# A change to a kernel

A Trainium2 kernel in Tile. Each change is traced through the code before it is run; then its result is given, and at the end why.

## The inputs

From the reference program:

~~~python
D_MODEL = 1024
BATCH = 1
SEQ = 512
DEPTH = 2
NSA_HEADS = 8
NSA_HEAD_DIM = 64
NSA_KV_HEADS = 2
NSA_GROUP = NSA_HEADS // NSA_KV_HEADS
NSA_WIDTH = NSA_HEADS * NSA_HEAD_DIM
KV_WIDTH = NSA_KV_HEADS * NSA_HEAD_DIM
CMP_LEN = 32
CMP_STRIDE = 16
CMP_HIDDEN = 256
SLC_LEN = 64
SLC_TOPN = 16
WINDOW = 512
Q_BLOCK = 128
RET_HEADS = 4
RET_HEAD_DIM = 128
RET_WIDTH = RET_HEADS * RET_HEAD_DIM
RET_CHUNK = 128
MEM_LEN = 256
MEM_HEADS = 4
MEM_HEAD_DIM = D_MODEL // MEM_HEADS
D_FF = 2816
EPS = 1e-6
NEG = -1e30
IN_SIZES = (NSA_WIDTH,
            KV_WIDTH, KV_WIDTH,
            KV_WIDTH, KV_WIDTH,
            KV_WIDTH, KV_WIDTH,
            NSA_HEADS * 3,
            RET_WIDTH, RET_WIDTH, RET_WIDTH, RET_WIDTH)
IN_WIDTH = sum(IN_SIZES)
IN_OFFSETS = tuple(int(o) for o in np.cumsum(IN_SIZES)[:-1])
kernel_name = "hymba_nsa_retention_macaron"
~~~

The reference program's inputs, by name, type and shape:

~~~text
x: float32 [1, 512, 1024]
mem: float32 [1, 256, 1024]
ffn1_pre_g: float32 [2, 1024]
ffn1_w_gate: float32 [2, 1024, 2816]
ffn1_w_up: float32 [2, 1024, 2816]
ffn1_w_down: float32 [2, 2816, 1024]
ffn1_post_g: float32 [2, 1024]
mix_pre_g: float32 [2, 1024]
w_in: float32 [2, 1024, 3352]
cmp_pe: float32 [2, 2, 32, 64]
cmp_w1: float32 [2, 2, 2048, 256]
cmp_w2: float32 [2, 2, 256, 64]
nsa_out_g: float32 [2, 512]
ret_gn_g: float32 [2, 512]
w_out: float32 [2, 1024, 1024]
mix_post_g: float32 [2, 1024]
xa_pre_g: float32 [2, 1024]
xa_mem_g: float32 [2, 1024]
xa_wq: float32 [2, 1024, 1024]
xa_wk: float32 [2, 1024, 1024]
xa_wv: float32 [2, 1024, 1024]
xa_wo: float32 [2, 1024, 1024]
xa_post_g: float32 [2, 1024]
ffn2_pre_g: float32 [2, 1024]
ffn2_w_gate: float32 [2, 1024, 2816]
ffn2_w_up: float32 [2, 1024, 2816]
ffn2_w_down: float32 [2, 2816, 1024]
ffn2_post_g: float32 [2, 1024]
~~~

## The kernel

This version passes the check below. Parts that the changes do not touch are left out, as marked.

~~~python
from contextlib import ExitStack
import numpy as np
import concourse.bass as bass
import concourse.tile as tile
from concourse import mybir
from concourse._compat import with_exitstack
F32 = mybir.dt.float32
F32R = mybir.dt.float32r
I32 = mybir.dt.int32
AF = mybir.ActivationFunctionType
ALU = mybir.AluOpType
AX = mybir.AxisListType
PSUM = bass.MemoryType.PSUM
P = 128
T = 512
NT = T // P
D = 1024
NC = D // P
DEPTH = 2
FF = 2816
NF = FF // P
NPAIR = NF // 2
PAIRS = tuple(tuple(range(j, min(j + 2, NPAIR))) for j in range(0, NPAIR, 2))
HALVES = (slice(0, T // 2), slice(T // 2, T))
MEM = 256
EPS = 1e-6
NEG = -1e30
H = 8
DH = 64
NCMP = 31
RH = 4
G_F1PRE, G_F1POST, G_MIXPRE, G_MIXPOST, G_XAPRE, G_XAMEM, G_XAPOST, G_F2PRE, G_F2POST = (8 * i for i in range(9))
G_NSA, G_RET, G_W2, G_PE = 72, 76, 80, 336
NSMALL = 400
C_ID, C_ALIBI, C_VALID, C_QS = 0, 128, 640, 641
NCONST = 645
FF_UNITS = {"ffn1": ("ffn1_gu", "ffn1_dn"), "ffn2": ("ffn2_gu", "ffn2_dn")}
@with_exitstack
def trunk(ctx: ExitStack, tc: tile.TileContext, a: dict, out: bass.AP):
    nc = tc.nc
    pe, act, dve, pool = nc.tensor, nc.scalar, nc.vector, nc.gpsimd
    cp = ctx.enter_context(tc.tile_pool(name="const", bufs=1))
    wp = ctx.enter_context(tc.tile_pool(name="wts", bufs=4))
    bp = ctx.enter_context(tc.tile_pool(name="work", bufs=1))
    sp = ctx.enter_context(tc.tile_pool(name="small", bufs=12))
    pp = ctx.enter_context(tc.tile_pool(name="psum", bufs=1, space=PSUM))
    slots = {"b": 18, "xs": 24, "h": 8, "kv": 6, "onsa": 1}
    def big(name, dt=F32, shape=(P, T), tag="b"):
        return bp.tile(list(shape), dt, name=name, tag=tag, bufs=slots[tag])
    def acc(name):
        return pp.tile([P, T], F32, name=name, tag="mm", bufs=4)
    def aux(name):
        return pp.tile([P, T], F32, name=name, tag="s", bufs=4)
    def tiny(name, n, dt=F32):
        return sp.tile([P, n], dt, name=name, tag="t%d" % n, bufs=4 if n > 8 else 16)
    small = [cp.tile([P, NSMALL], F32, name=f"small{l}") for l in range(DEPTH)]
    x = [cp.tile([P, T], F32, name=f"x{c}") for c in range(NC)]
    cst = cp.tile([P, NCONST], F32, name="cst")
# ... lines 59 to 61 left out
    def raw_unit(src, n):
        raw = wp.tile([P, 1024], F32, name="raw", tag="raw", bufs=6)[:, :n]
        nc.sync.dma_start(raw, src)
        return raw
    def split_unit(raw, n=1024):
        hi = wp.tile([P, 1024], F32R, name="whi", tag="whi", bufs=4)[:, :n]
        lo = wp.tile([P, 1024], F32R, name="wlo", tag="wlo", bufs=4)[:, :n]
        act.activation(hi, raw, AF.Copy)
        dve.tensor_tensor(lo, raw, hi.bitcast(F32), op=ALU.subtract)
        return hi, lo
    def unit(src, n):
        return split_unit(raw_unit(src, n), n)
    def pair_tile(name):
        t = wp.tile([P, 1024], F32, name=name, tag="raw", bufs=6)
        return [t[:, :T], t[:, T:]]
    nc.sync.dma_start(small[0], a["small"][0])
    for c in range(2):
        nc.sync.dma_start(x[c], a["xT"][c])
    first = {(0, 0): raw_unit(a["ffn1_gu"][0, 0, 0], 1024)}
    for c in (2, 3):
        nc.sync.dma_start(x[c], a["xT"][c])
    first[1, 0] = raw_unit(a["ffn1_gu"][0, 1, 0], 1024)
    for c in range(4, NC):
        nc.sync.dma_start(x[c], a["xT"][c])
    first[0, 1] = raw_unit(a["ffn1_gu"][0, 0, 1], 1024)
    nc.sync.dma_start(cst, a["consts"])
    nc.sync.dma_start(small[1], a["small"][1])
    half1, half2 = [], []
    for l in range(DEPTH):
        s = small[l]
        for g, lst in ((G_F1POST, half1), (G_F2POST, half2)):
            hg = cp.tile([P, NC], F32, name=f"hg{l}_{g}")
            dve.tensor_scalar(hg, s[:, g : g + NC], 0.5, None, op0=ALU.mult)
            lst.append(hg)
    def mm3(ps, ah, al, bh, bl, start, stop, more=False):
        pe.matmul(ps, ah, bh, start=start, stop=False, skip_group_check=more)
        pe.matmul(ps, ah, bl, start=False, stop=False, skip_group_check=more)
        pe.matmul(ps, al, bh, start=False, stop=stop, skip_group_check=more)
    def split(src, name, gain=None, tag="b"):
        hi = big(name + "h", F32R, tag=tag)
        lo = big(name + "l", F32R, tag=tag)
        if gain is None:
            act.activation(hi, src, AF.Copy)
            dve.tensor_tensor(lo, src, hi.bitcast(F32), op=ALU.subtract)
        else:
            act.activation(hi, src, AF.Copy, scale=gain)
            dve.scalar_tensor_tensor(lo, src, gain, hi.bitcast(F32), op0=ALU.mult, op1=ALU.subtract)
        return hi, lo
    def newton(v, n):
        i1 = tiny("rs_i", n, I32)
        dve.tensor_scalar(i1, v.bitcast(I32), 1, None, op0=ALU.logical_shift_right)
        y = tiny("rs_y", n)
        dve.tensor_scalar(y.bitcast(I32), i1, -1.0, 1597463007.0, op0=ALU.mult, op1=ALU.add)
        for _ in range(3):
            t = tiny("rs_t", n)
            dve.tensor_tensor(t, y, y, op=ALU.mult)
            t2 = tiny("rs_u", n)
            dve.scalar_tensor_tensor(t2, t, -0.5, v, op0=ALU.mult, op1=ALU.mult)
            y2 = tiny("rs_y", n)
            dve.scalar_tensor_tensor(y2, t2, 1.5, y, op0=ALU.add, op1=ALU.mult)
            y = y2
        return y
    def sumsq(acc_t, src, c, eng):
        if c == 0:
            n = src.shape[-1]
            acc_t = big("ssq")[:, :n]
            act.activation(acc_t, src, AF.Square)
            return acc_t
        sq = big("sq")[:, : acc_t.shape[-1]]
        act.activation(sq, src, AF.Square)
        eng.tensor_tensor(acc_t, acc_t, sq, op=ALU.add)
        return acc_t
    def rms_cols(ssq, n, width, cols=None):
        nt = width // P
        ps = aux("rms_ps")
        for j in range(nt):
            pe.transpose(ps[:, j * P : (j + 1) * P], ssq[:, j * P : (j + 1) * P], ident)
        t = tiny("rms_s", nt)
        dve.tensor_reduce(t, ps[:, :width].rearrange("p (j n) -> p j n", n=P), axis=AX.X, op=ALU.add)
        if cols is not None:
            dve.tensor_tensor(t, t, cols[1], op=ALU.mult)
        v = tiny("rms_v", nt)
        dve.tensor_scalar(v, t, 1.0 / n, EPS, op0=ALU.mult, op1=ALU.add)
        r = newton(v, nt)
        if cols is not None:
            dve.tensor_tensor(r, r, cols[0], op=ALU.mult)
        return r
    def row_bc(cols, nt):
        ps = aux("bc_ps")
        for j in range(nt):
            pe.transpose(ps[:, j * P : (j + 1) * P], cols[:, j : j + 1].to_broadcast([P, P]), ident)
        return ps[:, : nt * P]
    xs = []
    def split_x(c, gcols, ts_=slice(0, T)):
        if len(xs) == c:
            xs.append((big("xsh", F32R, tag="xs"), big("xsl", F32R, tag="xs")))
        hi, lo = xs[c][0][:, ts_], xs[c][1][:, ts_]
        g = gcols[:, c : c + 1]
        act.activation(hi, x[c][:, ts_], AF.Copy, scale=g)
        dve.scalar_tensor_tensor(lo, x[c][:, ts_], g, hi.bitcast(F32), op0=ALU.mult, op1=ALU.subtract)
    ops = {}
    def direct(c, g, ts_=slice(0, T)):
        k, top = c % 4, c < 4
        if ts_.start == 0:
            ops["x", c] = big("xg")
        xg = ops["x", c]
        act.activation(xg[:, ts_], x[c][:, ts_], AF.Copy, scale=g[:, c : c + 1])
        if top:
            if ts_.start == 0:
                if k % 2 == 0:
                    ops["t1", k // 2] = (big("x1h", F32R, tag="xs"), big("x1l", F32R, tag="xs"))
                u = slice(k % 2 * 256, k % 2 * 256 + 256)
                hi, lo = [t[:, u] for t in ops["t1", k // 2]]
                act.activation(hi, xg[:, :256], AF.Copy)
                dve.tensor_tensor(lo, xg[:, :256], hi.bitcast(F32), op=ALU.subtract)
                ops[1, k] = hi, lo
        else:
            if ts_.start == 0:
                ops["t3", k] = (big("x3h", F32R, tag="xs"), big("x3l", F32R, tag="xs"))
            hi, lo = [t[:, ts_] for t in ops["t3", k]]
            act.activation(hi, xg[:, ts_], AF.Copy)
            dve.tensor_tensor(lo, xg[:, ts_], hi.bitcast(F32), op=ALU.subtract)
            ops[3, k], ops[4, k] = [tuple(t[:, u] for t in ops["t3", k]) for u in HALVES]
    def combos():
        h7 = big("x7h", F32R, shape=(P, 4, T), tag="onsa")
        for k in range(4):
            top, bot = ops.pop(("x", k)), ops.pop(("x", k + 4))
            b = [top[:, HALVES[0]], top[:, HALVES[1]], bot[:, HALVES[0]], bot[:, HALVES[1]]]
            t5, t7 = big("xt"), big("xt")
            pool.tensor_tensor(t7[:, :256], b[3], b[1], op=ALU.subtract)
            dve.tensor_tensor(t5[:, :256], b[1], b[0], op=ALU.subtract)
            dve.tensor_tensor(t5[:, 256:], b[3], t5[:, :256], op=ALU.subtract)
            pool.tensor_tensor(t7[:, 256:], t5[:, 256:], b[2], op=ALU.subtract)
            for o, t, hi in ((5, t5, None), (7, t7, h7[:, k])):
                hi = big("x5h", F32R, tag="xs") if hi is None else hi
                lo = big("x5l", F32R, tag="xs")
                act.activation(hi, t, AF.Copy)
                dve.tensor_tensor(lo, t, hi.bitcast(F32), op=ALU.subtract)
                for u in range(2):
                    ops[o + u, k] = hi[:, HALVES[u]], lo[:, HALVES[u]]
    def follow(c, nxt, ts_=slice(0, T)):
        seven, g = nxt[:2]
        (direct if seven else split_x)(c, g, ts_)
        if seven and c == NC - 1 and ts_.stop == T:
            combos()
    def gcols(l, col):
        return small[l][:, col : col + NC]
    def prenorm():
        xh, xl = [h for h, _ in xs], [lo for _, lo in xs]
        xs.clear()
        return xh, xl, *prenorm_rows()
    def prenorm_rows():
        ssq, part = None, None
        for c in range(4):
            ssq = sumsq(ssq, x[c], c, pool)
        for c in range(4, NC):
            part = sumsq(part, x[c], c - 4, dve)
        dve.tensor_tensor(ssq, ssq, part, op=ALU.add)
        cols = rms_cols(ssq, D, T)
        ps = row_bc(cols, NT)
        bc = big("rstd_bc")
        act.activation(bc, ps, AF.Copy)
        return cols, bc
    def postnorm(y, ssq, gains, nxt, ts_=slice(0, T), cols=None):
        w = ts_.stop - ts_.start
        if ts_.start == 0 and len(nxt) == 3:
            nxt[2]()
        ps = row_bc(rms_cols(ssq[:, ts_], D, w, cols), w // P)
        for c in (0, 4, 1, 5, 2, 6, 3, 7) if nxt[0] else range(NC):
            t = big("yn")[:, :w]
            dve.scalar_tensor_tensor(t, y[c][:, ts_], gains[:, c : c + 1], ps, op0=ALU.mult, op1=ALU.mult)
            (dve if c == 0 else pool).tensor_tensor(x[c][:, ts_], x[c][:, ts_], t, op=ALU.add)
            follow(c, nxt, ts_)
    def out_proj(src, l, oh, ol):
        y, ssq = [], None
        for c in range(NC):
            wh, wl = unit(src[l, c], 1024)
            ps = acc("ps_o")
            for k in range(NC):
                s = slice(k * P, (k + 1) * P)
                mm3(ps, wh[:, s], wl[:, s], oh[k], ol[k], k == 0, k == NC - 1)
            ssq = sumsq(ssq, ps, c, dve if c == NC - 1 else pool)
            yc = big("y")
            dve.tensor_copy(yc, ps)
            y.append(yc)
        return y, ssq
    def out_halves(src, l, oh, ol, gains, nxt):
        y, ssq, w = [], None, {}
        for c in range(NC):
            wh, wl = unit(src[l, c], 1024)
            y.append(big("y"))
            if c >= NC - 2:
                w[c] = wh, wl
                continue
            ps = acc("ps_o")
            for k in range(NC):
                s = slice(k * P, (k + 1) * P)
                mm3(ps, wh[:, s], wl[:, s], oh[k], ol[k], k == 0, k == NC - 1)
            ssq = sumsq(ssq, ps, c, pool)
            dve.tensor_copy(y[c], ps)
        for ts_ in HALVES:
            for c in w:
                ps = acc("ps_o")[:, : T // 2]
                for k in range(NC):
                    s = slice(k * P, (k + 1) * P)
                    mm3(ps, w[c][0][:, s], w[c][1][:, s], oh[k][:, ts_], ol[k][:, ts_], k == 0, k == NC - 1)
                sq = big("sq")[:, : T // 2]
                act.activation(sq, ps, AF.Square)
                dve.tensor_tensor(ssq[:, ts_], ssq[:, ts_], sq, op=ALU.add)
                dve.tensor_copy(y[c][:, ts_], ps)
            postnorm(y, ssq, gains, nxt, ts_)
    class Pair:
        def __init__(self, src, j):
            self.src, self.j, self.w, self.r = src, j, {}, {}
        def load(self, q):
            k = self.j, q
            return first.pop(k) if k in first else raw_unit(self.src[self.j, q], 1024)
        def add(self, t, u):
            pool.tensor_tensor(t, t, u, op=ALU.add)
        def raw(self, n):
            if n == 1:
                self.a = self.load(0)
            elif n == 2:
                self.b = self.load(1)
            elif n == 7:
                self.c = self.load(2)
                self.add(self.a, self.c)
            elif n == 5:
                self.d = self.load(3)
                self.add(self.c, self.d)
                return self.c
            elif n == 6:
                self.add(self.a, self.d)
            elif n == 3:
                self.add(self.a, self.b)
            return self.b if n == 2 else self.d if n == 4 else self.a
        def weights(self, n):
            self.w[n] = split_unit(self.r.pop(n) if n in self.r else self.raw(n))
        def product(self, n, ps, o, start=True):
            if n not in self.w:
                self.weights(n)
            wh, wl = self.w.pop(n)
            for u in range(2):
                for k in range(4):
                    s = slice(u * 512 + k * P, u * 512 + (k + 1) * P)
                    xh, xl = ops[o, k]
                    mm3(ps[:, HALVES[u]], wh[:, s], wl[:, s], xh, xl, start and u == 0 and k == 0, u == 1 and k == 3, not start)
        def kept(self, ps):
            t = big("gk")
            act.activation(t, ps, AF.Copy)
            return t
        def p1(self):
            self.A = acc("ps_gu")
            self.product(1, self.A, 1)
            self.s1 = self.kept(self.A)
        def p2(self):
            self.product(2, self.A, 3, start=False)
        def p7(self):
            self.C = aux("ps_gc")
            self.product(7, self.C, 7)
            self.s7 = self.kept(self.C)
        def p5(self):
            self.B = acc("ps_gu")
            self.product(5, self.B, 5)
            self.s5 = self.kept(self.B)
        def p6(self):
            self.product(6, self.B, 6, start=False)
            self.e = big("ge")
            dve.tensor_tensor(self.e, self.B, self.s1, op=ALU.subtract)
            pool.tensor_tensor(self.s5, self.e, self.s5, op=ALU.subtract)
        def p4(self):
            self.product(4, self.C, 8, start=False)
            dve.tensor_tensor(self.s7, self.e, self.s7, op=ALU.subtract)
            dve.tensor_tensor(self.s5, self.s5, self.C, op=ALU.subtract)
        def p3(self):
            ps = acc("ps_gu")
            self.product(3, ps, 4)
            dve.tensor_tensor(self.e, ps, self.e, op=ALU.subtract)
        def swiglu(self, bc, hs):
            for q in ((self.A, self.e), (self.s5, self.s7)):
                g1, th = big("g1"), big("th")
                for ts_, t in zip(HALVES, q):
                    dve.tensor_tensor(g1[:, ts_], t[:, :256], bc[:, ts_], op=ALU.mult)
                act.activation(th, g1, AF.Tanh, scale=0.5)
                dve.scalar_tensor_tensor(g1, th, 1.0, g1, op0=ALU.add, op1=ALU.mult)
                for ts_, t in zip(HALVES, q):
                    dve.tensor_tensor(g1[:, ts_], g1[:, ts_], t[:, 256:], op=ALU.mult)
                hs.append(split(g1, "h", 0.5, tag="h"))
    warm = {}
    def ffn_first(l, which, filler=None):
        def run():
            if filler:
                filler()
            ps_ = warm[l, which] = [Pair(a[FF_UNITS[which][0]][l], j) for j in PAIRS[0]]
            for n in (1, 2):
                for p in ps_:
                    p.weights(n)
            ps_[0].r[7] = ps_[0].raw(7)
        return run
    def ffn(l, which, gains, nxt, prep=None):
        gu, dn = FF_UNITS[which]
        y, ssq = [None] * NC, None
        for gi, js in enumerate(PAIRS):
            if gi == 0:
                ps_ = warm.pop((l, which))
                for n in ("p1", "p2"):
                    for p in ps_:
                        getattr(p, n)()
                for n in ("p7", "p5"):
                    getattr(ps_[0], n)()
                cols, bc = prenorm_rows()
                sq = tiny("cols2", NT)
                dve.tensor_tensor(sq, cols, cols, op=ALU.mult)
            else:
                ps_ = [Pair(a[gu][l], j) for j in js]
            hs = []
            for p in ps_:
                for n in ("p1", "p7", "p5", "p2", "p6", "p4", "p3"):
                    if gi > 0 or n not in ("p1", "p2") and (p is ps_[1] or n not in ("p7", "p5")):
                        getattr(p, n)()
                p.swiglu(bc, hs)
            f0, n = 2 * js[0], len(hs)
            last = gi == len(PAIRS) - 1
            if prep and last:
                prep()
            per = 1024 // (n * P)
            parts = []
            def down():
                for c0 in range(0, NC, per):
                    raw = wp.tile([P, 1024], F32, name="raw", tag="raw", bufs=6)
                    nc.sync.dma_start(raw.rearrange("p (c n) -> p c n", c=per),
                                      a[dn][l, c0 : c0 + per, :, f0 * P : (f0 + n) * P].rearrange("c p n -> p c n"))
                    wh, wl = split_unit(raw)
                    for u in range(per):
                        yield c0 + u, [(wh[:, s], wl[:, s]) for s in
                                       (slice((u * n + k) * P, (u * n + k + 1) * P) for k in range(n))]
            if last and nxt is None:
                down_halves(list(down()), hs, y, gains, (cols, sq))
                return
            for c, w in down():
                ps = acc("ps_dn")
                for k in range(n):
                    mm3(ps, *w[k], *hs[k], k == 0, k == n - 1)
                if gi == 0:
                    y[c] = big("y")
                    act.activation(y[c], ps, AF.Copy)
                else:
                    dve.tensor_tensor(y[c], ps, y[c], op=ALU.add)
                if last:
                    ssq = sumsq(ssq, y[c], c, dve if c == NC - 1 else pool)
        postnorm(y, ssq, gains, nxt, cols=(cols, sq))
    def down_halves(w, hs, y, gains, cols):
        n = len(hs)
        for hf, ts_ in enumerate(HALVES):
            ssq = None
            for c, wc in w:
                ps = acc("ps_dn")[:, : T // 2]
                for k in range(n):
                    mm3(ps, *wc[k], hs[k][0][:, ts_], hs[k][1][:, ts_], k == 0, k == n - 1)
                dve.tensor_tensor(y[c][:, ts_], ps, y[c][:, ts_], op=ALU.add)
                ssq = sumsq(ssq, y[c][:, ts_], c, dve if c == NC - 1 else pool)
            ps = row_bc(rms_cols(ssq, D, T // 2, [t[:, 2 * hf : 2 * hf + 2] for t in cols]), NT // 2)
            for c in range(NC):
                t = big("yn")[:, : T // 2]
                dve.scalar_tensor_tensor(t, y[c][:, ts_], gains[:, c : c + 1], ps, op0=ALU.mult, op1=ALU.mult)
                (dve if c % 2 == 0 else pool).tensor_tensor(x[c][:, ts_], x[c][:, ts_], t, op=ALU.add)
                nc.sync.dma_start(out[c][:, ts_], x[c][:, ts_])
    mem_rows = {}
    kv = {}
    def mem_norm():
        ssq = None
        for c in range(NC):
            m = bp.tile([P, MEM], F32, name="memc", tag="mc", bufs=3)
            nc.scalar.dma_start(m, a["memT"][c])
            ssq = sumsq(ssq, m, c, pool)
        cols = rms_cols(ssq, D, MEM)
        ps = row_bc(cols, 2)
        bc = cp.tile([P, MEM], F32, name="mem_bc")
        act.activation(bc, ps, AF.Copy)
        keep = cp.tile([P, 2], F32, name="mem_cols")
        dve.tensor_copy(keep, cols)
        mem_rows["bc"], mem_rows["cols"] = bc, keep
    def mem_split(l):
        mh, ml = [], []
        for c in range(NC):
            m = bp.tile([P, MEM], F32, name="memc", tag="mc", bufs=3)
            nc.scalar.dma_start(m, a["memT"][c])
            hl = big("memg", F32R, tag="xs").rearrange("p (s m) -> p s m", s=2)
            g = small[l][:, G_XAMEM + c : G_XAMEM + c + 1]
            act.activation(hl[:, 0], m, AF.Copy, scale=g)
            dve.scalar_tensor_tensor(hl[:, 1], m, g, hl[:, 0].bitcast(F32), op0=ALU.mult, op1=ALU.subtract)
            mh.append(hl[:, 0])
            ml.append(hl[:, 1])
        kv["m", l] = (mh, ml)
    def mem_keys(l, c0, c1):
        mh, ml = kv["m", l]
        for c in range(c0, c1):
            wh, wl = unit(a["wk"][l, c], 1024)
            ps = acc("ps_mk")[:, :MEM]
            for k in range(NC):
                s = slice(k * P, (k + 1) * P)
                mm3(ps, wh[:, s], wl[:, s], mh[k], ml[k], k == 0, k == NC - 1)
            if c % 2 == 0:
                kv["k", l, c // 2] = big("mk", shape=(P, 2, MEM), tag="kv")
            dve.tensor_tensor(kv["k", l, c // 2][:, c % 2], ps, mem_rows["bc"], op=ALU.mult)
    def mem_values(l, half):
        mh, ml = kv["m", l]
        ps = [acc("ps_mv") for _ in range(2)]
        for kg in range(4):
            wh, wl = unit(a["wv"][l, half, kg], 1024)
            for kk in range(2):
                k = kg * 2 + kk
                s = slice(kk * 512, (kk + 1) * 512)
                for m in range(2):
                    ms = slice(m * P, (m + 1) * P)
                    mm3(ps[m], mh[k][:, ms], ml[k][:, ms], wh[:, s], wl[:, s], k == 0, k == NC - 1)
        for m in range(2):
            t = big("mv", tag="kv")
            act.activation(t, ps[m], AF.Copy, scale=mem_rows["cols"][:, m : m + 1])
            kv["v", l, m, half] = t
    def mixer(l, nxt, filler=None, prep=None):
# ... lines 483 to 485 left out
        xh, xl, cols, bc = prenorm()
        def fm(j):
            wh, wl = unit(a["win_fm"][l, j], 1024)
            ps = acc("ps_fm")
            for k in range(NC):
                s = slice(k * P, (k + 1) * P)
                mm3(ps, wh[:, s], wl[:, s], xh[k], xl[k], k == 0, k == NC - 1)
            return ps
        def fm_plain(j, name, tag="b"):
            t = big(name, tag=tag)
            dve.tensor_tensor(t, fm(j), bc, op=ALU.mult)
            return t
        def tm(src, n, per):
            ps = [acc("ps_tm") for _ in range(NT)]
            for k0 in range(0, NC, per):
                kn = min(per, NC - k0)
                wh, wl = unit(src[:, k0 * n : (k0 + kn) * n], kn * n)
                for kk in range(kn):
                    k = k0 + kk
                    s = slice(kk * n, (kk + 1) * n)
                    for i in range(NT):
                        ts_ = slice(i * P, (i + 1) * P)
                        mm3(ps[i][:, :n], xh[k][:, ts_], xl[k][:, ts_], wh[:, s], wl[:, s], k == 0, k == NC - 1)
            return ps
        kb = sp.tile([P, 4, 64], F32, name="kb", tag="kb", bufs=1)
# ... lines 511 to 526 left out
        def compress(v, f, ph, u0, u1):
            for u in range(u0, u1):
                w1 = raw_unit(a["cmp_w1"][l, v][:, u * 1024 : (u + 1) * 1024], 1024)
                for q4 in range(4):
                    lp = u * 4 + q4
                    rhs = f[lp // 8][:, lp % 8].rearrange("p g n -> p (g n)")
                    for hc in range(2):
                        pe.matmul(ph[hc], w1[:, q4 * 256 + hc * P : q4 * 256 + (hc + 1) * P], rhs,
                                  start=lp == 0, stop=lp == 15)
        def hidden(ph):
            hid = big("hid")[:, :128].rearrange("p (c g n) -> p c g n", c=2, g=2)
            th = big("hth")[:, :128].rearrange("p (c g n) -> p c g n", c=2, g=2)
            for hc in range(2):
                p3 = ph[hc].rearrange("p (g n) -> p g n", g=2)
                act.activation(th[:, hc], p3, AF.Tanh, scale=0.5)
                dve.scalar_tensor_tensor(hid[:, hc], th[:, hc], 1.0, p3, op0=ALU.add, op1=ALU.mult)
            return hid
# ... lines 544 to 588 left out
        gates = sp.tile([P, NT, 24], F32, name="gates", tag="gates", bufs=2)
# ... lines 590 to 593 left out
        act.activation(gates, gates, AF.Tanh, scale=0.5)
# ... lines 595 to 597 left out
        o_nsa = bp.tile([P, NT, T], F32, name="onsa", tag="onsa", bufs=1)
# ... lines 599 to 631 left out
        def stack_keys(g):
            rows = slice(g * DH, (g + 1) * DH)
            other = slice((1 - g) * DH, (2 - g) * DH)
            for b in range(2):
                kh, kl = big("ksth", F32R), big("kstl", F32R)
                act.activation(kh[rows], ksel[b][rows], AF.Copy)
                act.activation(kh[other], ksel[b][rows], AF.Copy)
                dve.tensor_tensor(kl[rows], ksel[b][rows], kh[rows].bitcast(F32), op=ALU.subtract)
                dve.tensor_tensor(kl[other], ksel[b][rows], kh[rows].bitcast(F32), op=ALU.subtract)
                kst[b, g] = (kh, kl)
        def head_query(h):
            odd = h % 2
            own = slice(odd * DH, (odd + 1) * DH)
            oth = slice((1 - odd) * DH, (2 - odd) * DH)
            q2 = big("q2", F32R)
            src = q[h // 2][own]
            act.activation(q2[own], src, AF.Copy)
            dve.tensor_tensor(q2[oth], src, q2[own].bitcast(F32), op=ALU.subtract)
            return q2
        def head_scores(h, b, q2):
# ... lines 652 to 674 left out
            return pr, sums
        def head_out(h, b, pr, sums):
            g = h // 4
            col = b * P + g * DH
# ... lines 679 to 728 left out
        sq = tiny("nsq", NT)
# ... lines 730 to 738 left out
        def to_fm(c, tiles):
            pt = aux("ps_ot")
            for i in range(NT):
                pe.transpose(pt[:, i * P : (i + 1) * P], tiles[i], ident)
            h_, l_ = split(pt, "o", sm[:, G_NSA + c : G_NSA + c + 1], tag="xs" if c < 4 else "h")
            oh.append(h_)
            ol.append(l_)
        def ret_scores(h):
            dec = big("dec")
            nc.scalar.dma_start(dec, a["decay"][h])
            t = big("ra")
            at = [big("ra"), t[:, :384], big("ra")[:, :256], t[:, 384:]]
            for j in range(NT):
                n = T - j * P
                ps = aux("ps_rs")
                pe.matmul(ps[:, :n], kr[h][:, j * P : (j + 1) * P], qr[h][:, j * P :], start=True, stop=True)
                dve.tensor_tensor(at[j], ps[:, :n], dec[:, :n], op=ALU.mult)
            return at
# ... lines 757 to 789 left out
        y, ssq = out_proj(a["wout"], l, oh, ol)
        postnorm(y, ssq, gcols(l, G_MIXPOST), nxt)
    def xattn(l, nxt, filler=None, mid=None, prep=None, halves=False):
        kk, vv = {}, {}
        def pair(t, name):
            hi, lo = big(name + "h", F32R), big(name + "l", F32R)
            act.activation(hi, t, AF.Copy)
            dve.tensor_tensor(lo, t, hi.bitcast(F32), op=ALU.subtract)
            return hi, lo
        def split_kv(h):
            hi, lo = pair(kv["k", l, h].rearrange("p c m -> p (c m)"), "xk")
            for c in range(2):
                kk[2 * h + c] = (hi[:, c * MEM : (c + 1) * MEM], lo[:, c * MEM : (c + 1) * MEM])
            if h % 2 == 0:
                for m in range(2):
                    vv[m, h // 2] = pair(kv["v", l, m, h // 2], "xv")
# ... lines 806 to 809 left out
        xh, xl, cols, bc = prenorm()
        oh, ol = [], []
        for h in range(4):
# ... lines 813 to 828 left out
            for ip in range(2):
# ... lines 830 to 842 left out
                for ii in range(2):
                    act.activation(p_[:, ii], ps[:, ii], AF.Exp, bias=nm[:, ii : ii + 1], scale=1.0 / 16,
                                   accum_out=sm2[:, ii : ii + 1])
                rc = tiny("xrc", 2)
                dve.reciprocal(rc, sm2)
                for ii in range(2):
                    dve.tensor_scalar(p_[:, ii], p_[:, ii], rc[:, ii : ii + 1], None, op0=ALU.mult)
                pn.append(p_)
            for m in range(2):
                pt = aux("ps_xt")
                for i in range(NT):
                    pe.transpose(pt[:, i * P : (i + 1) * P], pn[i // 2][:, i % 2, m * P : (m + 1) * P], ident)
                h_, l_ = split(pt, "xpT")
                pTh.append(h_)
                pTl.append(l_)
            for c in range(2):
                f = 2 * h + c
                ps = aux("ps_xo")
                fs = slice((f % 4) * P, (f % 4 + 1) * P)
                for m in range(2):
                    v_h, v_l = vv[m, f // 4]
                    mm3(ps, v_h[:, fs], v_l[:, fs], pTh[m], pTl[m], m == 0, m == 1)
                h_, l_ = split(ps, "xo", tag="xs" if f < 4 else "h")
                oh.append(h_)
                ol.append(l_)
        if prep:
            prep()
        if halves:
            out_halves(a["wo"], l, oh, ol, gcols(l, G_XAPOST), nxt)
        else:
            y, ssq = out_proj(a["wo"], l, oh, ol)
            postnorm(y, ssq, gcols(l, G_XAPOST), nxt)
    def keys(l, c0, c1):
        return lambda: mem_keys(l, c0, c1)
    def values(l, *halves):
        return lambda: [mem_values(l, h) for h in halves]
    def split_mem(l):
        return lambda: mem_split(l)
    def first_prep():
        mem_norm()
        mem_split(0)
    ffn_first(0, "ffn1")()
    for c in range(NC):
        follow(c, (True, gcols(0, G_F1PRE)))
    ffn(0, "ffn1", half1[0], (False, gcols(0, G_MIXPRE)), prep=first_prep)
    mixer(0, (False, gcols(0, G_XAPRE)), filler=keys(0, 0, 7), prep=split_mem(0))
    xattn(0, (True, gcols(0, G_F2PRE), ffn_first(0, "ffn2", keys(1, 0, 4))), filler=lambda: (mem_keys(0, 7, 8), mem_values(0, 0)), mid=values(0, 1), prep=split_mem(1))
    ffn(0, "ffn2", half2[0], (True, gcols(1, G_F1PRE), ffn_first(1, "ffn1", keys(1, 4, 8))), prep=split_mem(1))
    ffn(1, "ffn1", half1[1], (False, gcols(1, G_MIXPRE)), prep=split_mem(1))
    mixer(1, (False, gcols(1, G_XAPRE)), filler=values(1, 0), prep=split_mem(1))
    xattn(1, (True, gcols(1, G_F2PRE), ffn_first(1, "ffn2")), filler=values(1, 1), halves=True)
    ffn(1, "ffn2", half2[1], None)
def _tiles(w):
    k, n = w.shape
    return np.ascontiguousarray(w.reshape(k // P, P, n // P, P).transpose(2, 1, 0, 3)).reshape(n // P, P, k)
def _rows(w):
    k, n = w.shape
    return np.ascontiguousarray(w.reshape(k // P, P, n).transpose(1, 0, 2)).reshape(P, k // P * n)
def _cols(v):
    return v.reshape(-1, P).T
def _consts():
# ... lines 904 to 912 left out
    for h in range(RH):
        gamma = 1.0 - 2.0 ** (-5.0 - h)
        e = c - p
        decay.append(np.where(e >= 0, gamma ** np.maximum(e, 0), 0.0) * P ** -0.5)
    t = (np.arange(NT)[None, :] * P + p)[:, :, None, None]
    n = np.arange(32)[None, None, None, :]
# ... lines 919 to 921 left out
def layout(i):
    f = {k: np.asarray(v) for k, v in i.items()}
    o = {}
    o["consts"], o["decay"], o["tcmp"] = _consts()
    o["xT"] = np.ascontiguousarray(f["x"][0].T).reshape(NC, P, T)
    o["memT"] = np.ascontiguousarray(f["mem"][0].T).reshape(NC, P, MEM)
    small = []
# ... lines 929 to 955 left out
def kernel(**inputs):
# ... lines 957 to 960 left out
    for name, v in layout(inputs).items():
        arrays[f"in_{name}_dram"] = v
        aps[name] = nc.dram_tensor(f"in_{name}_dram", v.shape, mybir.dt.from_np(v.dtype), kind="ExternalInput").ap()
    out = nc.dram_tensor("out_0_dram", (NC, P, T), F32, kind="ExternalOutput").ap()
# ... lines 965 to 970 left out
~~~

## The check

Each version is built for the chip and then run in the instruction-level simulator with its race detector on. The run must end, and the outputs must be finite and agree with the reference within bounds. A version can fail by a data race, a semaphore race, a deadlock, NaN or inf, wrong values, a read of memory that it has not written, or a refusal by the build. The simulator fills memory that was never written with NaN and refuses most reads of bytes that still belong to an earlier tile. Tile gives a tile its slot at its first write; tiles of one tag take their slots in the order in which the code first writes them, while other ready work may be reordered; a deadlock over slots is found when the kernel is built.

## Change 1, to the kernel above

~~~diff
--- before.py
+++ after.py
@@ -20,7 +20,6 @@
 FF = 2816
 NF = FF // P
 NPAIR = NF // 2
-PAIRS = tuple(tuple(range(j, min(j + 2, NPAIR))) for j in range(0, NPAIR, 2))
 HALVES = (slice(0, T // 2), slice(T // 2, T))
 MEM = 256
 EPS = 1e-6
@@ -75,15 +74,13 @@
         t = wp.tile([P, 1024], F32, name=name, tag="raw", bufs=6)
         return [t[:, :T], t[:, T:]]
     nc.sync.dma_start(small[0], a["small"][0])
-    for c in range(2):
+    nc.sync.dma_start(x[0], a["xT"][0])
+    first = {(0, 0): raw_unit(a["ffn1_gu"][0, 0, 0], 1024)}
+    for c in range(1, 4):
         nc.sync.dma_start(x[c], a["xT"][c])
-    first = {(0, 0): raw_unit(a["ffn1_gu"][0, 0, 0], 1024)}
-    for c in (2, 3):
-        nc.sync.dma_start(x[c], a["xT"][c])
-    first[1, 0] = raw_unit(a["ffn1_gu"][0, 1, 0], 1024)
+    first[0, 1] = raw_unit(a["ffn1_gu"][0, 0, 1], 1024)
     for c in range(4, NC):
         nc.sync.dma_start(x[c], a["xT"][c])
-    first[0, 1] = raw_unit(a["ffn1_gu"][0, 0, 1], 1024)
     nc.sync.dma_start(cst, a["consts"])
     nc.sync.dma_start(small[1], a["small"][1])
     half1, half2 = [], []
@@ -160,50 +157,33 @@
         act.activation(hi, x[c][:, ts_], AF.Copy, scale=g)
         dve.scalar_tensor_tensor(lo, x[c][:, ts_], g, hi.bitcast(F32), op0=ALU.mult, op1=ALU.subtract)
     ops = {}
-    def direct(c, g, ts_=slice(0, T)):
-        k, top = c % 4, c < 4
-        if ts_.start == 0:
-            ops["x", c] = big("xg")
-        xg = ops["x", c]
-        act.activation(xg[:, ts_], x[c][:, ts_], AF.Copy, scale=g[:, c : c + 1])
-        if top:
-            if ts_.start == 0:
-                if k % 2 == 0:
-                    ops["t1", k // 2] = (big("x1h", F32R, tag="xs"), big("x1l", F32R, tag="xs"))
-                u = slice(k % 2 * 256, k % 2 * 256 + 256)
-                hi, lo = [t[:, u] for t in ops["t1", k // 2]]
-                act.activation(hi, xg[:, :256], AF.Copy)
-                dve.tensor_tensor(lo, xg[:, :256], hi.bitcast(F32), op=ALU.subtract)
-                ops[1, k] = hi, lo
-        else:
-            if ts_.start == 0:
-                ops["t3", k] = (big("x3h", F32R, tag="xs"), big("x3l", F32R, tag="xs"))
-            hi, lo = [t[:, ts_] for t in ops["t3", k]]
-            act.activation(hi, xg[:, ts_], AF.Copy)
-            dve.tensor_tensor(lo, xg[:, ts_], hi.bitcast(F32), op=ALU.subtract)
-            ops[3, k], ops[4, k] = [tuple(t[:, u] for t in ops["t3", k]) for u in HALVES]
-    def combos():
+    def blocks_of(xh, xl):
+        for k in range(4):
+            for i, (c, u) in enumerate(((k, 0), (k, 1), (k + 4, 0), (k + 4, 1))):
+                ops[i + 1, k] = xh[c][:, HALVES[u]], xl[c][:, HALVES[u]]
+    def combos(g):
+        sums = []
         h7 = big("x7h", F32R, shape=(P, 4, T), tag="onsa")
+        def put(o, k, t, hi, lo):
+            act.activation(hi, t, AF.Copy)
+            dve.tensor_tensor(lo, t, hi.bitcast(F32), op=ALU.subtract)
+            for u in range(2):
+                ops[o + u, k] = hi[:, HALVES[u]], lo[:, HALVES[u]]
         for k in range(4):
-            top, bot = ops.pop(("x", k)), ops.pop(("x", k + 4))
-            b = [top[:, HALVES[0]], top[:, HALVES[1]], bot[:, HALVES[0]], bot[:, HALVES[1]]]
+            b = []
+            for c in (k, k + 4):
+                xg = big("xg")
+                act.activation(xg, x[c], AF.Copy, scale=g[:, c : c + 1])
+                b += [xg[:, HALVES[0]], xg[:, HALVES[1]]]
             t5, t7 = big("xt"), big("xt")
+            dve.tensor_tensor(t5[:, :256], b[1], b[0], op=ALU.subtract)
             pool.tensor_tensor(t7[:, :256], b[3], b[1], op=ALU.subtract)
-            dve.tensor_tensor(t5[:, :256], b[1], b[0], op=ALU.subtract)
             dve.tensor_tensor(t5[:, 256:], b[3], t5[:, :256], op=ALU.subtract)
             pool.tensor_tensor(t7[:, 256:], t5[:, 256:], b[2], op=ALU.subtract)
-            for o, t, hi in ((5, t5, None), (7, t7, h7[:, k])):
-                hi = big("x5h", F32R, tag="xs") if hi is None else hi
-                lo = big("x5l", F32R, tag="xs")
-                act.activation(hi, t, AF.Copy)
-                dve.tensor_tensor(lo, t, hi.bitcast(F32), op=ALU.subtract)
-                for u in range(2):
-                    ops[o + u, k] = hi[:, HALVES[u]], lo[:, HALVES[u]]
-    def follow(c, nxt, ts_=slice(0, T)):
-        seven, g = nxt[:2]
-        (direct if seven else split_x)(c, g, ts_)
-        if seven and c == NC - 1 and ts_.stop == T:
-            combos()
+            put(5, k, t5, big("x5h", F32R, tag="xs"), big("x5l", F32R, tag="xs"))
+            sums.append(t7)
+        for k in range(4):
+            put(7, k, sums[k], h7[:, k], big("x7l", F32R, tag="xs"))
     def gcols(l, col):
         return small[l][:, col : col + NC]
     def prenorm():
@@ -224,14 +204,14 @@
         return cols, bc
     def postnorm(y, ssq, gains, nxt, ts_=slice(0, T), cols=None):
         w = ts_.stop - ts_.start
-        if ts_.start == 0 and len(nxt) == 3:
-            nxt[2]()
+        if ts_.start == 0 and nxt[0]:
+            nxt[0]()
         ps = row_bc(rms_cols(ssq[:, ts_], D, w, cols), w // P)
-        for c in (0, 4, 1, 5, 2, 6, 3, 7) if nxt[0] else range(NC):
+        for c in range(NC):
             t = big("yn")[:, :w]
             dve.scalar_tensor_tensor(t, y[c][:, ts_], gains[:, c : c + 1], ps, op0=ALU.mult, op1=ALU.mult)
             (dve if c == 0 else pool).tensor_tensor(x[c][:, ts_], x[c][:, ts_], t, op=ALU.add)
-            follow(c, nxt, ts_)
+            split_x(c, nxt[1], ts_)
     def out_proj(src, l, oh, ol):
         y, ssq = [], None
         for c in range(NC):
@@ -273,28 +253,28 @@
     class Pair:
         def __init__(self, src, j):
             self.src, self.j, self.w, self.r = src, j, {}, {}
+        def quarter(self, q):
+            return self.src[self.j, q]
         def load(self, q):
             k = self.j, q
-            return first.pop(k) if k in first else raw_unit(self.src[self.j, q], 1024)
-        def add(self, t, u):
-            pool.tensor_tensor(t, t, u, op=ALU.add)
+            return first.pop(k) if k in first else raw_unit(self.quarter(q), 1024)
+        def add(self, t, q):
+            pool.dma_start(t, self.quarter(q), accum_op=ALU.add)
+            return t
         def raw(self, n):
             if n == 1:
-                self.a = self.load(0)
-            elif n == 2:
-                self.b = self.load(1)
-            elif n == 7:
-                self.c = self.load(2)
-                self.add(self.a, self.c)
-            elif n == 5:
-                self.d = self.load(3)
-                self.add(self.c, self.d)
-                return self.c
-            elif n == 6:
-                self.add(self.a, self.d)
-            elif n == 3:
-                self.add(self.a, self.b)
-            return self.b if n == 2 else self.d if n == 4 else self.a
+                self.t = self.load(0)
+                return self.t
+            if n == 7:
+                return self.add(self.t, 2)
+            if n == 5:
+                self.u = self.load(2)
+                return self.add(self.u, 3)
+            if n == 6:
+                return self.add(self.u, 0)
+            if n == 3:
+                return self.add(self.u, 1)
+            return self.load({2: 1, 4: 3}[n])
         def weights(self, n):
             self.w[n] = split_unit(self.r.pop(n) if n in self.r else self.raw(n))
         def product(self, n, ps, o, start=True):
@@ -310,6 +290,21 @@
             t = big("gk")
             act.activation(t, ps, AF.Copy)
             return t
+        def plain(self, f, xh, xl, bc, hs):
+            pss = [acc("ps_gu") for _ in range(2)]
+            for q in range(2):
+                k0 = "q", 2 * f + q
+                wh, wl = self.w.pop(k0) if k0 in self.w else split_unit(self.load(2 * f + q))
+                for k in range(4):
+                    for u in range(2):
+                        s = slice(u * 512 + k * P, u * 512 + (k + 1) * P)
+                        mm3(pss[u], wh[:, s], wl[:, s], xh[4 * q + k], xl[4 * q + k], q == k == 0, q == 1 and k == 3)
+            g1, th = big("g1"), big("th")
+            dve.tensor_tensor(g1, pss[0], bc, op=ALU.mult)
+            act.activation(th, g1, AF.Tanh, scale=0.5)
+            dve.scalar_tensor_tensor(g1, th, 1.0, g1, op0=ALU.add, op1=ALU.mult)
+            dve.tensor_tensor(g1, g1, pss[1], op=ALU.mult)
+            hs.append(split(g1, "h", 0.5, tag="h"))
         def p1(self):
             self.A = acc("ps_gu")
             self.product(1, self.A, 1)
@@ -337,7 +332,7 @@
             ps = acc("ps_gu")
             self.product(3, ps, 4)
             dve.tensor_tensor(self.e, ps, self.e, op=ALU.subtract)
-        def swiglu(self, bc, hs):
+        def swiglu(self, bc, hs, tag="h"):
             for q in ((self.A, self.e), (self.s5, self.s7)):
                 g1, th = big("g1"), big("th")
                 for ts_, t in zip(HALVES, q):
@@ -346,70 +341,71 @@
                 dve.scalar_tensor_tensor(g1, th, 1.0, g1, op0=ALU.add, op1=ALU.mult)
                 for ts_, t in zip(HALVES, q):
                     dve.tensor_tensor(g1[:, ts_], g1[:, ts_], t[:, 256:], op=ALU.mult)
-                hs.append(split(g1, "h", 0.5, tag="h"))
+                hs.append(split(g1, "h", 0.5, tag=tag))
     warm = {}
     def ffn_first(l, which, filler=None):
         def run():
             if filler:
                 filler()
-            ps_ = warm[l, which] = [Pair(a[FF_UNITS[which][0]][l], j) for j in PAIRS[0]]
-            for n in (1, 2):
-                for p in ps_:
-                    p.weights(n)
-            ps_[0].r[7] = ps_[0].raw(7)
+            ps_ = warm[l, which] = [Pair(a[FF_UNITS[which][0]][l], j) for j in range(NPAIR)]
+            for q in range(2):
+                ps_[0].w["q", q] = split_unit(ps_[0].load(q))
         return run
     def ffn(l, which, gains, nxt, prep=None):
-        gu, dn = FF_UNITS[which]
-        y, ssq = [None] * NC, None
-        for gi, js in enumerate(PAIRS):
-            if gi == 0:
-                ps_ = warm.pop((l, which))
-                for n in ("p1", "p2"):
-                    for p in ps_:
-                        getattr(p, n)()
-                for n in ("p7", "p5"):
-                    getattr(ps_[0], n)()
-                cols, bc = prenorm_rows()
-                sq = tiny("cols2", NT)
-                dve.tensor_tensor(sq, cols, cols, op=ALU.mult)
-            else:
-                ps_ = [Pair(a[gu][l], j) for j in js]
-            hs = []
-            for p in ps_:
-                for n in ("p1", "p7", "p5", "p2", "p6", "p4", "p3"):
-                    if gi > 0 or n not in ("p1", "p2") and (p is ps_[1] or n not in ("p7", "p5")):
-                        getattr(p, n)()
-                p.swiglu(bc, hs)
-            f0, n = 2 * js[0], len(hs)
-            last = gi == len(PAIRS) - 1
-            if prep and last:
-                prep()
+        dn = FF_UNITS[which][1]
+        pairs = warm.pop((l, which))
+        y, state = [None] * NC, {"ssq": None}
+        ORDER = "p1", "p5", "p2", "p7", "p6", "p4", "p3"
+        def weights(f0, n):
             per = 1024 // (n * P)
-            parts = []
-            def down():
-                for c0 in range(0, NC, per):
-                    raw = wp.tile([P, 1024], F32, name="raw", tag="raw", bufs=6)
-                    nc.sync.dma_start(raw.rearrange("p (c n) -> p c n", c=per),
-                                      a[dn][l, c0 : c0 + per, :, f0 * P : (f0 + n) * P].rearrange("c p n -> p c n"))
-                    wh, wl = split_unit(raw)
-                    for u in range(per):
-                        yield c0 + u, [(wh[:, s], wl[:, s]) for s in
-                                       (slice((u * n + k) * P, (u * n + k + 1) * P) for k in range(n))]
-            if last and nxt is None:
-                down_halves(list(down()), hs, y, gains, (cols, sq))
-                return
-            for c, w in down():
+            for c0 in range(0, NC, per):
+                raw = wp.tile([P, 1024], F32, name="raw", tag="raw", bufs=6)
+                nc.sync.dma_start(raw.rearrange("p (c n) -> p c n", c=per),
+                                  a[dn][l, c0 : c0 + per, :, f0 * P : (f0 + n) * P].rearrange("c p n -> p c n"))
+                wh, wl = split_unit(raw)
+                for u in range(per):
+                    yield c0 + u, [(wh[:, s], wl[:, s]) for s in
+                                   (slice((u * n + k) * P, (u * n + k + 1) * P) for k in range(n))]
+        def down(f0, hs, final):
+            n = len(hs)
+            for c, w in weights(f0, n):
                 ps = acc("ps_dn")
                 for k in range(n):
                     mm3(ps, *w[k], *hs[k], k == 0, k == n - 1)
-                if gi == 0:
+                if f0 == 0:
                     y[c] = big("y")
                     act.activation(y[c], ps, AF.Copy)
                 else:
                     dve.tensor_tensor(y[c], ps, y[c], op=ALU.add)
-                if last:
-                    ssq = sumsq(ssq, y[c], c, dve if c == NC - 1 else pool)
-        postnorm(y, ssq, gains, nxt, cols=(cols, sq))
+                if final:
+                    state["ssq"] = sumsq(state["ssq"], y[c], c, dve if c == NC - 1 else pool)
+        xh, xl, cols, bc = prenorm()
+        sq = tiny("cols2", NT)
+        dve.tensor_tensor(sq, cols, cols, op=ALU.mult)
+        blocks_of(xh, xl)
+        hs = []
+        for p in pairs[:2]:
+            for f in range(2):
+                p.plain(f, xh, xl, bc, hs)
+                if p is pairs[0] and f == 1:
+                    combos(gcols(l, G_F1PRE if which == "ffn1" else G_F2PRE))
+        f0 = 0
+        for p in pairs[2:]:
+            final = p is pairs[-1]
+            for n in ORDER:
+                getattr(p, n)()
+            mine = []
+            if len(hs) == 4:
+                down(f0, hs, False)
+                f0, hs = f0 + 4, []
+            p.swiglu(bc, hs, "xs" if final else "h")
+        if prep:
+            prep()
+        if nxt is None:
+            down_halves(list(weights(f0, len(hs))), hs, y, gains, (cols, sq))
+            return
+        down(f0, hs, True)
+        postnorm(y, state["ssq"], gains, nxt, cols=(cols, sq))
     def down_halves(w, hs, y, gains, cols):
         n = len(hs)
         for hf, ts_ in enumerate(HALVES):
@@ -883,14 +879,14 @@
         mem_split(0)
     ffn_first(0, "ffn1")()
     for c in range(NC):
-        follow(c, (True, gcols(0, G_F1PRE)))
-    ffn(0, "ffn1", half1[0], (False, gcols(0, G_MIXPRE)), prep=first_prep)
-    mixer(0, (False, gcols(0, G_XAPRE)), filler=keys(0, 0, 7), prep=split_mem(0))
-    xattn(0, (True, gcols(0, G_F2PRE), ffn_first(0, "ffn2", keys(1, 0, 4))), filler=lambda: (mem_keys(0, 7, 8), mem_values(0, 0)), mid=values(0, 1), prep=split_mem(1))
-    ffn(0, "ffn2", half2[0], (True, gcols(1, G_F1PRE), ffn_first(1, "ffn1", keys(1, 4, 8))), prep=split_mem(1))
-    ffn(1, "ffn1", half1[1], (False, gcols(1, G_MIXPRE)), prep=split_mem(1))
-    mixer(1, (False, gcols(1, G_XAPRE)), filler=values(1, 0), prep=split_mem(1))
-    xattn(1, (True, gcols(1, G_F2PRE), ffn_first(1, "ffn2")), filler=values(1, 1), halves=True)
+        split_x(c, gcols(0, G_F1PRE))
+    ffn(0, "ffn1", half1[0], (None, gcols(0, G_MIXPRE)), prep=first_prep)
+    mixer(0, (None, gcols(0, G_XAPRE)), filler=keys(0, 0, 7), prep=split_mem(0))
+    xattn(0, (ffn_first(0, "ffn2", keys(1, 0, 4)), gcols(0, G_F2PRE)), filler=lambda: (mem_keys(0, 7, 8), mem_values(0, 0)), mid=values(0, 1), prep=split_mem(1))
+    ffn(0, "ffn2", half2[0], (ffn_first(1, "ffn1", keys(1, 4, 8)), gcols(1, G_F1PRE)), prep=split_mem(1))
+    ffn(1, "ffn1", half1[1], (None, gcols(1, G_MIXPRE)), prep=split_mem(1))
+    mixer(1, (None, gcols(1, G_XAPRE)), filler=values(1, 0), prep=split_mem(1))
+    xattn(1, (ffn_first(1, "ffn2"), gcols(1, G_F2PRE)), filler=values(1, 1), halves=True)
     ffn(1, "ffn2", half2[1], None)
 def _tiles(w):
     k, n = w.shape
~~~

### Trace

1. The hunks, in the diff's order.
- `PAIRS` goes.
- Prologue: `x[0]`, quarter (0,0), `x[1..3]`, quarter (0,1), `x[4..7]`. Buffers: `raw` tag, 2 of 6.
- `direct`, the old `combos` and `follow` go. `blocks_of` maps the `xs` tiles into `ops[1..4, k]`. The new `combos(g)` writes `x7h` (tag `onsa`), `xg` and `xt` (tag `b`), `x5h`, `x5l` and `x7l` (tag `xs`).
- `postnorm`: `nxt[0]` is now the callback and `nxt[1]` the gains; it always calls `split_x`.
- `Pair`: `add` becomes an accumulating DMA on the Pool queue; `raw` keeps `t` and `u`; `plain` is new (two `mm` PSUM tiles, one `h` pair per call).
- `swiglu` takes a tag. `ffn_first` creates all `NPAIR` pairs and splits two quarters.
- `ffn`: `prenorm()`, two plain pairs, then products for the remaining nine, with `down` one pair late.
- Call sites: new `nxt` tuples.

2. Names. `NPAIR = NF // 2` = 22 // 2 = 11, so `pairs[:2]` is 0 and 1 and `pairs[2:]` is 2 to 10. Every printed user of `nxt` reads index 0 or 1; the printed callers pass `(None, ...)` or `(ffn_first(...), ...)`. `prenorm` takes its tiles from `xs`, which eight `split_x` calls fill before `ffn(0, "ffn1", ...)`. `warm.pop((l, which))` finds what `ffn_first` stored. `mine` is unused. Nothing fails in the naming.

3. Do the weight sums stay the same? Old product 7: q0+q2. New: `self.add(self.t, 2)` on q0 gives q0+q2. Product 5: q2+q3 in both. Product 6: old (q0+q2)+q3, new u+q0 = q2+q3+q0. Product 3: all four in both. `ORDER` runs p1, p5, p2, p7, p6, p4, p3, so `t` is set by p1 before p7 and `u` by p5 before p6 and p3. The sums agree.

4. Is `accum_op` legal? The Trainium skill's page on DMA ties per-element accumulate to SWDGE, issued from GpSimd; `pool` is `nc.gpsimd`, with fp32 on both sides. The same page warns that an accumulate must not overlap another access of its bytes; the earlier load and the reads by `split_unit` are tile accesses of `t` and `u` that Tile orders by semaphores. This is no fault.

5. Does `plain` compute the same thing as the products? Expand the products, with X1 to X4 the activation blocks. s5 ends as p6-p1-p7-p4 with p6=(q0+q2+q3)(X4-X2+X1), p7=(q0+q2)(X4-X2), p4=q3(X4-X2+X1-X3), which leaves q2·X1+q3·X3. So feature 1 uses q2 and q3 unsigned, and feature 0, through A = q0·X1+q1·X3, uses q0 and q1. `self.load(2 * f + q)` with `xh[4 * q + k]` matches that, and the columns `u * 512 + k * P` are those of `product`. Each PSUM tile starts at q == k == 0 and stops at q=1, k=3. The values hold up.

6. Tag `h` has 8 slots. Two plain pairs times two features times a hi/lo split is 8 tiles. Pair 2 reaches `down(f0, hs, False)` with four entries before its own `swiglu` takes `h` slots, so the first eight can be freed. The count fits.

7. Tag `xs` has `slots = {... "xs": 24 ...}`, and the diff does not touch that line. Add up what an `ffn` holds.
First trip of `split_x`, c=0: `xsh`, `xsl`, 2 tiles. Middle, c=4: 10. Last, c=7: 16.
`blocks_of` creates no tile; it makes `ops[1, k]` and `ops[2, k]` views of chunk k and `ops[3, k]` and `ops[4, k]` views of chunk k+4.
`combos`: k=0 writes `x5h`, `x5l`, making 18; k=3 makes 24. All slots are taken.
The second loop then does `put(7, k, sums[k], h7[:, k], big("x7l", F32R, tag="xs"))`: k=0 is tile 25, k=3 tile 28.

8. Can any of the 24 be free when tile 25 is first written? Its first write is `dve.tensor_tensor(lo, t, ...)` in `put`. Readers of each tile after that point:
- chunks 0 to 3, both hi and lo: `self.product(1, self.A, 1)` reads `ops[1, k]`, k=0 to 3, in each of pairs 2 to 10. `ops[2, k]` is never read, but it is half of the same tile and frees nothing.
- chunks 4 to 7: `self.product(2, self.A, 3, start=False)` and `self.product(3, ps, 4)` read them in each of pairs 2 to 10.
- `x5h`, `x5l`: `product(5, ..., 5)` and `product(6, ..., 6)`, in each of pairs 2 to 10.
`mm3` reads both hi and lo. Plain pair 1 also reads the first 16. So no tile of the 24 loses its last reader before pair 10.

9. Can those readers run ahead of the write? Pair 2's p7, `self.product(7, self.C, 7)`, reads `ops[7, k]`, whose lo part is `x7l`, and pair 10's p3 follows it on the TensorEngine. Could the scheduler move pair 10's reads forward instead? The reads of pair 10 need its `acc("ps_gu")` tiles, from tag `mm` with 4 slots. The accumulators A of pair 2 and later pairs are read in `swiglu`, which also needs `self.s7` and `self.e`, both built with product 7 or 4. Products 7 and 4 need `x7l`. So pair 2 keeps `mm` slots until `x7l` exists, and tiles of one tag are first written in code order. With A and B per pair, the four slots stop the line well before pair 10. The cycle is: `x7l` waits for an `xs` release, the release waits for pair 10's products, and those wait for pair 2's products, which wait for `x7l`.

10. Does the old packing explain why 24 once sufficed? Old: `x1h`/`x1l` shared two chunks per tile, 2×2=4; `x3h`/`x3l` 8; `x5h`/`x5l` 8; `x7l` 4; sum 24, exactly the limit. The new form keeps whole chunks for the top half, 8 instead of 4, so 28. The excess of four is real.

11. Remaining places. The last pair's `swiglu(bc, hs, "xs")` asks for four more `xs` tiles, after pair 10's products, when earlier tiles can be freed; it is not reached. `x7h` takes the single `onsa` slot, no other holder being alive in the first `ffn`. The lines left out of `mixer` and `xattn` come after the first `ffn` and do not bear on it. The prologue DMAs write distinct tiles.

12. Weighing. The only fault found is the `xs` overcommit in the first `ffn(0, "ffn1", ...)`, and it does not depend on data or schedule. It would be met at the build, before any simulated instruction, since Tile finds slot deadlocks then. The forecast is a deadlock at the first write of `x7l`.

Verdict before the run: it deadlocks (chance of passing: 4 in 100).

### Result

The version deadlocked.

~~~text
DeadlockException: Deadlock detected!
Tile kb_16060 (needed by I-16062, InstMemset from kernel.py::508) is waiting for a slot of tag 'kb' (without tag= or offset=, a tile's tag is its name) of pool 'small' (bufs=1); all of that tag's slots are held by kb_4069.
Tile memc_3486 (needed by I-3487, InstDMACopy from kernel.py::431) is waiting for a slot of tag 'mc' of pool 'work' (bufs=3); all of that tag's slots are held by memc_3472, memc_3476, memc_3481.
Tile x7l_396 (needed by I-398, InstTensorTensor from kernel.py::169) is waiting for a slot of tag 'xs' of pool 'work' (bufs=24); all of that tag's slots are held by x5h_350, x5h_364, x5h_378, x5h_392, x5l_351, x5l_365, x5l_379, x5l_393, xsh_112, xsh_116, xsh_120, xsh_124, xsh_128, xsh_132, xsh_136, xsh_140, xsl_113, xsl_117, xsl_121, xsl_125, xsl_129, xsl_133, xsl_137, xsl_141.
Tile whi_850 (needed by I-852, InstActivation from kernel.py::68) is waiting for a slot of tag 'whi' (without tag= or offset=, a tile's tag is its name) of pool 'wts' (bufs=4); all of that tag's slots are held by whi_651, whi_715, whi_778, whi_814.
Tile ps_dn_797 (needed by I-798, InstMatmult from kernel.py::94) is waiting for a slot of tag 'mm' of pool 'psum' (bufs=4); all of that tag's slots are held by ps_dn_782, ps_gu_552, ps_gu_585, ps_gu_745.
Tile raw_1193 (needed by I-1194, InstDMACopy from kernel.py::63) is waiting for a slot of tag 'raw' (without tag= or offset=, a tile's tag is its name) of pool 'wts' (bufs=6); all of that tag's slots are held by raw_1011, raw_1105, raw_848, raw_884, raw_945, raw_978.
If the tiles on a line above must be live at the same time, raise bufs= for their tag or give some of them another tag.
  line 961, in kernel: with tile.TileContext(nc) as tc:
~~~

## Trying a fix

Steps 7 to 9 found this: `x7l_396` is the 25th tile of tag `xs`, and the message lists the 24 holders: sixteen `xsh`/`xsl` and eight `x5h`/`x5l`. The repair can house four `x7l` elsewhere; tag `b` has room and costs no memory.

~~~diff
--- before.py
+++ after.py
@@ -184,5 +184,5 @@
             sums.append(t7)
         for k in range(4):
-            put(7, k, sums[k], h7[:, k], big("x7l", F32R, tag="xs"))
+            put(7, k, sums[k], h7[:, k], big("x7l", F32R))
     def gcols(l, col):
         return small[l][:, col : col + NC]
~~~

Tag `xs` stays at 24. Tag `b` has 18 slots: `rstd_bc`, eight `y` and four `x7l` leave five. A pair keeps `s1`, `s5`, `s7` and `e`; `s1` ends in `p6`, so `swiglu` holds three plus `g1` and `th`, exactly five. Four late `xs` pairs, eight `memg` and sixteen inputs fit after releases. The remaining risk is a fault that the deadlock hid, perhaps in the accumulating DMA; a pass is likelier. Chance of passing: 77 in 100.

The patched version passed the check.

The run confirms that moving the four `x7l` tiles to tag `b` removes the deadlock; the version was not run on a chip. This cures the fault, adds no wait to `xs`, and keeps every part of the change, but takes four slots that were spare in tag `b`. "Four late `xs` pairs" is wrong: the last `swiglu` makes two pairs, four tiles. Packing the first halves of chunks 0 to 3 into four tiles, as `direct` did, would also bring the sum to 24 once the plain pairs have read the whole chunks.

## Why change 1 failed

Tiles that must be live together have to fit the slots of their tag; the message and the readers in the code both show it. A tile is freed whole, so a half that no product reads stays held with the half that is still read. In the first kernel `x1h` and `x1l` packed the first halves of two chunks into one tile, which kept the sum within the slots.

On a chip. The build stops while the instructions are being ordered, so no program exists and nothing reaches a chip.

The trace in hindsight. Steps 7 and 8 and the conclusion of step 9 decided it, and the message bears them out.

Step 9 has two false statements. "`self.s7` and `self.e`, both built with product 7 or 4" is wrong for `self.e`, which comes from products 1, 5, 6 and 3; of the two only `self.s7` uses product 7. The turn of `swiglu` that reads `self.A` reads `self.e` and not `self.s7`. The conclusion still stands, because `self.s7` and `self.e` are both of tag `b`, and `self.s7` is first written in `p7`, before `self.e` in `p6`. So `self.e` waits for product 7, and the last readers of A, B and the tile of `p3` wait for `self.e`. "With A and B per pair" miscounts: `p3` takes a third `acc("ps_gu")`, so a pair takes three `mm` tiles.

Step 10 names four tiles of the old form `x7l`; the first kernel names them `x5l`. Its count of 24 holds.

Step 2 says that the printed callers pass one of two tuples; it overlooks `ffn(1, "ffn2", half2[1], None)`, for which `ffn` tests `nxt is None` and returns before `postnorm`, so nothing follows from the slip.

Step 11 set aside lines left out of `mixer` and `xattn`, and the last pair's request for four more `xs` tiles was not reached in the first run. Both are unchanged in the patched version, which passed, as is the accumulating DMA of step 4.

To carry over. When a change adds tiles to a tag or lengthens their use, add up the tiles of the tag that are live together and find each tile's last reader. A tile beyond the slots may simply wait for a release; it deadlocks where every release waits, directly or through other tiles, for that same tile.
